# A change to a kernel

A Trainium2 kernel in raw Bass. Each change is traced through the code before it is run; then its result is given, and at the end why.

## The inputs

From the reference program:

~~~python
D_MODEL = 1024
BATCH = 1
SEQ = 256
DEPTH = 1
ATTN_HEADS = 8
HEAD_DIM = D_MODEL // 16
ATTN_WIDTH = ATTN_HEADS * HEAD_DIM
ROPE_DIM = HEAD_DIM // 4
ROPE_THETA = 500000.0
MOBA_BLOCK = 256
MOBA_TOP_K = 3
QUERY_CHUNK = 64
POOL_WINDOWS = (2, 4, 8, 16)
POOL_GROUPS = len(POOL_WINDOWS)
POOL_WIDTH = D_MODEL // 2
POOL_GROUP_DIM = POOL_WIDTH // POOL_GROUPS
N_BRANCHES = 2
IN_WIDTH = 3 * ATTN_WIDTH + POOL_WIDTH + N_BRANCHES * D_MODEL
D_FF = 2816
CONV_WIDTH = 3
EPS = 1e-6
NEG_INF = -1e30
DEPTH_2 = 2
MLA_HEADS = 8
MLA_NOPE = 64
MLA_ROPE = 32
MLA_V = 64
Q_LORA = 384
KV_LORA = 256
ROPE_BASE = 10000.0
DSA_HEADS = 8
DSA_DIM = 64
IDX_HEADS = 8
IDX_DIM = 32
TOPK_MAX = 256
D_MIX = MLA_HEADS * MLA_V + DSA_HEADS * DSA_DIM
N_EXPERTS = 16
N_GROUPS = 4
EXPERTS_PER_GROUP = N_EXPERTS // N_GROUPS
TOP_K_EXPERTS = 2
GROUP_SCORE_K = 2
D_FF_EXPERT = 512
ALPHA = (2.0 * DEPTH_2) ** 0.25
BETA = (8.0 * DEPTH_2) ** -0.25
Q_BLOCK = 128
LN_EPS = 1e-5
RMS_EPS = 1e-6
def setup_inputs(seed=0):
    out = dict(first_inputs(seed))
    for name, value in second_inputs(seed + 1).items():
        if name != "x":
            out[name + "_2"] = value
    return out
def setup_inputs(seed=0):
    import zlib
    import numpy as np
    out = dict(_drawn_inputs(seed))
    spreads = {}
    factors = {'norm_mix_g': 3.395,
     'q_norm_g': 8.0,
     'k_norm_g': 8.0,
     'norm_ffn_g': 2.992,
     'conv_b': 3.099,
     'q_norm_g_2': 8.0,
     'kv_norm_g_2': 8.0,
     'router_bias_2': 4.12}
    for name, (base, spread) in spreads.items():
        noise = np.random.default_rng([zlib.crc32(name.encode()), seed]).standard_normal(out[name].shape)
        drawn = base * np.exp(spread * noise) if base else spread * noise
        out[name] = __import__('jax').numpy.asarray(drawn.astype(out[name].dtype))
    for name, factor in factors.items():
        out[name] = (out[name] * factor).astype(out[name].dtype)
    return out
~~~

## The kernel

This version passes the check below. Parts that the changes do not touch are left out, as marked.

~~~python
from contextlib import ExitStack
import numpy as np
import concourse.bass as bass
from concourse import mybir
F32 = mybir.dt.float32
F32R = mybir.dt.float32r
BF16 = mybir.dt.bfloat16
ACT = mybir.ActivationFunctionType
ALU = mybir.AluOpType
AX = mybir.AxisListType
P = 128
SEQ, D = 256, 1024
HALVES = SEQ // P
DC = D // P
HEADS, HD = 8, 64
# ... lines 16 to 26 left out
QC, KVC = Q_LORA // P, KV_LORA // P
ROPE2 = KR // 2
MLA_D = HD + KR
IDX_HEADS, IDX_D = 8, 32
# ... lines 31 to 40 left out
EXPERTS, EGROUPS, EPG, TOP_E = 16, 4, 4, 2
# ... lines 42 to 54 left out
RING = 3
SLAB = 2048
FM_BANKS = 4
S_QK, S_VU, S_GATE, S_BA, S_BP, S_OUT = 0, 4, 8, 16, 18, 20
# ... lines 59 to 67 left out
DQ_WIDTH = WIDTH // 2
# ... lines 69 to 92 left out
V_G1 = 0
# ... lines 94 to 132 left out
    for half in range(HALVES):
        q = half * P + np.arange(P)
        at = half * SEQ
# ... lines 136 to 157 left out
    both = np.stack([gain, shift]).astype(np.float32)
# ... lines 159 to 161 left out
class Waits:
    def __init__(self, eng, sems):
        self.eng, self.sems, self.count = eng, sems, {}
    def next(self, name, k=1):
        self.count[name] = self.count.get(name, 0) + k
        self.eng.wait_ge(self.sems[name], self.count[name])
    def skip(self, name, k=1):
        self.count[name] = self.count.get(name, 0) + k
    def upto(self, name, n):
        if n > 0:
            self.eng.wait_ge(self.sems[name], n)
def build(nc, A, out):
    ctx = ExitStack()
    with ctx:
        def sb(name, shape, dt=F32):
            return ctx.enter_context(nc.sbuf_tensor(name, shape, dt))
        S = {name: ctx.enter_context(nc.semaphore(name)) for name in SEMAPHORES}
        bank = [ctx.enter_context(nc.psum_tensor(f"bank{i}", [P, 512], F32)) for i in range(8)]
# ... lines 180 to 188 left out
        xs = sb("xs", [P, DC, 2 * SEQ], F32R)
        raw = sb("raw", [P, RING, SLAB])
# ... lines 191 to 193 left out
        with nc.sbuf_tensor("marks", [P, P + 2], BF16) as marks, \
                nc.sbuf_tensor("picked", [P, HALVES * EXPERTS], BF16) as picked:
            pass
        value = sb("value", [P, HALVES, WIDTH])
        with nc.sbuf_tensor("q_r", [P, SLAB], F32R) as q_r, nc.sbuf_tensor("k_r", [P, SLAB], F32R) as k_r:
# ... lines 199 to 201 left out
        with nc.sbuf_tensor("router_gb", [P, 2, DC, EXPERTS], F32) as router_gb:
# ... lines 203 to 206 left out
        with nc.sbuf_tensor("attention_slot", [P, SLAB], F32) as attention_slot:
            pass
        logit = sb("logit", [P, 2, SEQ])
# ... lines 210 to 219 left out
        with nc.sbuf_tensor("hi", [P, RING, SLAB], F32R) as hi, \
                nc.sbuf_tensor("lo", [P, RING, SLAB], F32R) as lo, \
                nc.sbuf_tensor("act_r", [P, 2 * 2 * 2 * SEQ], F32R) as act_r, \
                nc.sbuf_tensor("gates", [P, 2 * DC, SEQ], F32) as gates:
            pass
        with nc.sbuf_tensor("rings", [P, 2 * RING, SLAB], F32), nc.sbuf_tensor("x_t", [P, DC, SEQ], F32) as x_t:
# ... lines 226 to 233 left out
        with nc.sbuf_tensor("low_x", [P, QC + KVC, 2 * SEQ], F32R) as low_x:
# ... lines 235 to 239 left out
        before, one = marks[:, 0:P], marks[:, P:P + 1]
# ... lines 241 to 260 left out
        T_DQ, T_DK, T_IK, T_IQ = 0, 4, 6, 10
        sparse_t = gates[:, 0:12, :]
# ... lines 263 to 293 left out
        def slab_of(tile, n, k):
            return lambda width: tile[:, n % RING, 0:k * width].rearrange("p (k n) -> p k n", k=k)
# ... lines 296 to 308 left out
        def high(n):
            return q_r[:] if apart_from_ring(n) else hi[:, n % RING, :]
        def low(n):
            return k_r[:] if apart_from_ring(n) else lo[:, n % RING, :]
# ... lines 313 to 318 left out
        def wait_raw(eng, n, j=None, per=0):
            eng.wait_ge(S[f"raw_in{n % RING}"], 16 * count(n // RING + 1, j, per // RING))
# ... lines 321 to 335 left out
            return more
        def fm_bank(n, low=False):
            return bank[(0 if low else 8 - FM_BANKS) + n % FM_BANKS]
        TURN_B = (5, 2, 3, 4)
# ... lines 340 to 346 stand in the diff
        N_STEPS = 2 * HEADS + 3
        def gate_groups_by(step):
            beside = (N_GATE - GATES_ALONE) * GATE_GROUPS - GROUPS_AHEAD - GROUPS_BEHIND
            return GATES_ALONE * GATE_GROUPS + GROUPS_AHEAD + beside * (step + 1) // N_STEPS
        def heads_of(i, part):
            at = part * SEQ
            if i < 2:
                return xs[:, 2 * i:2 * i + 2, at:at + SEQ], bank[6 + i][:].rearrange("p (c t) -> p c t", c=2)
            at += (i - 2) * P
            return xs[:, 4:8, at:at + P], bank[2 + i][:].rearrange("p (c t) -> p c t", c=4)
# ... lines 357 to 360 left out
        def prob_bias(i, keys):
            return spare[:, (i % 4) * SEQ:(i % 4) * SEQ + keys]
# ... lines 363 to 365 left out
        def _(sp):
            def load(n, src, j=None, per=0):
                k, width = src.shape[1], src.shape[2]
                if j is not None or n >= RING:
                    sp.wait_ge(S["lo_done"], count(n - RING + 1, j, per))
                dst = raw[:, n % RING, 0:k * width].rearrange("p (k n) -> p k n", k=k)
# ... lines 372 to 402 left out
            for layer in range(LAYERS):
# ... lines 404 to 423 left out
                def moe_load(m, src):
# ... lines 425 to 431 left out
                    elif m < ATTENTION_SLOT:
                        sp.wait_ge(S["lo_done"], b + L_O + 2 + m - RAW_SLOT)
# ... lines 434 to 475 left out
        def _(pool):
# ... lines 477 to 486 left out
            def slab_low(n, size=SLAB):
                wait_slab(pool, "lo_done", n - 1)
                wait_slab(pool, "hi_done", n)
# ... lines 490 to 493 left out
                ins.then_inc(S["lo_done"], 1)
            spare4 = spare.rearrange("p (i n) -> p i n", i=4)
            def rotate(x1, x2, tmp, shape):
# ... lines 497 to 500 left out
                nc.gpsimd.tensor_tensor(x1, tmp(0), tmp(1), ALU.subtract).then_inc(S["rope_summed"], 1)
# ... lines 502 to 509 left out
            for layer in range(LAYERS):
# ... lines 511 to 538 left out
                for v in range(4):
                    nc.gpsimd.tensor_copy(stage[:, :, 2 + v, IDX_D * v:IDX_D * (v + 1)],
                                          proj[:, :, AT_IK:AT_IK + IDX_D]).then_inc(S["staged"], 1)
# ... lines 542 to 565 left out
        def _(act):
            w = Waits(act, S)
            split = [0]
            def split_hi(n, j=None, per=0, size=SLAB):
                wait_raw(act, n, j, per)
                wait_slot(act, "slab_used", n, j, per)
                nc.scalar.copy(high(n)[:, 0:size], raw[:, n % RING, 0:size]).then_inc(S["hi_done"], 1)
            def split_quarter(n, i):
# ... lines 574 to 578 left out
                if i == 3:
                    ins.then_inc(S["hi_done"], 1)
# ... lines 581 to 593 left out
            def first_params():
                loads = [(rows[V_G1:V_BG, :], A["norm_mix_g"][0].rearrange("(c p) -> c p", p=P)),
# ... lines 596 to 619 left out
                    nc.scalar.activation(scratch(i), src, ACT.Square, accum_out=stat[:, 0, i:i + 1])\
                        .then_inc(S["squares_summed"], 1)
            def centred_squares(i):
                w.next("ln_mean_step", 2)
# ... lines 624 to 630 stand in the diff
                    src = fm_bank(fm[0], low)[:, 0:k * SEQ].rearrange("p (c t) -> p c t", c=k)
                    if gain is None:
                        nc.scalar.copy(to[:, b:b + k, 0:SEQ], src).then_inc(S["fm_hi"], 1)
                    else:
                        for c in range(k):
# ... lines 636 to 641 stand in the diff
                def exps(i):
                    act.wait_ge(S["logits"], base + i + 1)
                    w.upto("flipped", base + i - 1)
                    keys = P * (i // HEADS + 1)
                    nc.scalar.activation(prob[:, i % 2, 0:keys], logit[:, i % 2, 0:keys], ACT.Exp,
                                         bias=row_min[:, i:i + 1], scale=-1.0,
                                         accum_out=row_sum[:, i:i + 1]).then_inc(S["probs"], 1)
                def turned(i):
                    act.wait_ge(S["flipped"], base + i + 1)
                    w.upto("weighted", base + i - 1)
                    nk = i // HEADS + 1
                    nc.scalar.copy(prob_t[:, i % 2, 0:nk, :],
# ... lines 654 to 663 left out
            def save_half(n, name, saves):
                wait_slab(act, "slab_used", n)
                for dst, src in saves:
                    nc.scalar.copy(dst, src).then_inc(S[name], 1)
            first_params()
            squares([x[:, i, :] for i in range(HALVES)], lambda i: xn[:, i, :],
                    after=lambda i: act.wait_ge(S[f"x_in{i}"], 16))
# ... lines 671 to 682 stand in the diff
            save_half(S_QK + 3, "qk_saved0", [(qk[:, 0, 512 * i:512 * (i + 1)], bank[i][:]) for i in range(2)])
            splits_to(S_VU + 2)
            table_params()
# ... lines 686 to 688 left out
            nc.scalar.copy(conv[:].rearrange("p t c -> p (t c)"), bank[3][:, 0:(TAPS + 1) * 2 * FFC])\
# ... lines 690 to 704 left out
            for i in range(2):
                nc.scalar.copy(pooled[:, 2 * i:2 * i + 2, :],
# ... lines 707 to 725 left out
            for g in range(GROUPS):
                nc.scalar.activation(xs[:, 4 + g, 0:SEQ], bank[6 + g // 2][:, (g % 2) * SEQ:(g % 2 + 1) * SEQ],
                                     ACT.Copy, scale=vec[:, V_PS + g:V_PS + g + 1]).then_inc(S["mixed_hi"], 1)
# ... lines 729 to 734 left out
            for i in range(4):
                w.next("ab_summed")
                nc.scalar.copy(xs[:, 2 * i:2 * i + 2, 0:SEQ], mix[:, 2 * i:2 * i + 2, :]).then_inc(S["mixed_hi"], 1)
# ... lines 738 to 746 left out
            def ffn_step(n, par, j, jj=None):
                first = jj is None
                split_hi(n + 2, jj, 6)
                for side in (0, 1):
# ... lines 751 to 753 left out
                    for c in range(2):
                        at = j * 2 + side * FFC + c
                        nc.scalar.activation(y[:, side, c, :], bank[side][:, c * SEQ:(c + 1) * SEQ], ACT.Identity,
                                             bias=conv[:, TAPS, bass.ds(at, 1)],
                                             scale=conv[:, 2, bass.ds(at, 1)]).then_inc(S["tap2"], 1)
# ... lines 759 to 765 left out
                nc.scalar.copy(act_s[:, par, :, 0:SEQ], y[:, 1, :, :]).then_inc(S["act_hi"], 1)
# ... lines 767 to 770 left out
            split[0] = S_BLOCK2 + 1
            splits_to(S_BLOCK2 + L_IN + 1)
            earlier = None
            for layer in range(LAYERS):
                b = layer_base(layer)
                feature_major(DC)
# ... lines 777 to 791 left out
                def turned_b(at):
                    act.wait_ge(S["turned_b"], 4 * layer + at + 1)
                    nc.scalar.copy(sparse_t[:, 2 * TURN_B[at]:2 * TURN_B[at] + 2, :],
                                   bank[6][:].rearrange("p (c t) -> p c t", c=2)).then_inc(S["copied_even"], 1)
# ... lines 796 to 804 stand in the diff
                                bank[QUP_BANKS[i]][:, 0:4 * MLA_D].rearrange("p (h d) -> p h d", h=4))])
                feature_major(QC + KVC, lambda c: V_QA + QC * layer + c if c < QC else V_KVA + KVC * layer + c - QC,
                              low=True, to=low_x)
                w.next("gain_sums")
                nc.scalar.copy(route[:, 4, :], bank[6][:, sums_at]).then_inc(S["copied_even"], 1)
# ... lines 810 to 815 left out
                for i in range(N_IDX):
                    idx_relu(i)
# ... lines 818 to 821 left out
                    if i + 1 == IDX_AFTER_UK:
                        save_half(b + L_UK, "kv_saved0",
                                  [(k_up[:, 0, :, 0:HD], bank[0][:].rearrange("p (h d) -> p h d", h=HEADS))])
                    if i + 1 == IDX_AFTER_UV:
                        save_half(b + L_UV, "kv_saved0", [(value[:, 0, :], bank[4][:])])
                for i in range(4):
                    w.next("turned_a")
                    nc.scalar.copy(q_t[:, 2 * i:2 * i + 2, :], q_turned(i)[:].rearrange("p (c t) -> p c t", c=2))\
                        .then_inc(S["copied_q"], 1)
                    w.skip("turned_a")
                def sparse_queries(i):
                    wait_slab(act, "slab_used", b + L_DQ + i)
                    nc.scalar.copy(sparse_t[:, T_DQ + 2 * i:T_DQ + 2 * i + 2, :],
                                   bank[6 + i][:].rearrange("p (c t) -> p c t", c=2)).then_inc(S["copied_even"], 1)
# ... lines 836 to 844 left out
                def heads_high(i):
                    act.wait_ge(S["heads_turned"], 4 * layer + i + 1)
                    dst, src = heads_of(i, 0)
                    nc.scalar.copy(dst, src).then_inc(S["heads_high"], 1)
# ... lines 849 to 863 left out
                def turned_even(half, c):
                    act.wait_ge(S["x_turned"], 8 * layer + 4 * half + 2 * c + 1)
                    dst, src = turned_rows(half, 2 * c)
                    nc.scalar.copy(dst, src).then_inc(S["x_turned_even"], 1)
# ... lines 868 to 873 left out
                def rows_high(half):
                    act.wait_ge(S["rstd_ready"], ROOTS_EARLIER + ROOTS_PER_LAYER * layer + 2 + half)
                    w.next("ln_centred", 2)
                    for i in range(2):
                        nc.scalar.activation(row_chunks(0, half, i), x_chunks(half, i), ACT.Copy,
                                             scale=stat[:, 2, half:half + 1]).then_inc(S["rows_hi"], 1)
# ... lines 880 to 893 left out
                nc.scalar.activation(route[:, 0, :], route[:, 5, :], ACT.Exp, scale=-1.0).then_inc(S["router_exp"], 1)
# ... lines 895 to 897 left out
                def with_gains(dst, src, chunk):
                    gain, shift = (columns[:, layer, 1, g, chunk:chunk + 1] for g in range(2))
# ... lines 900 to 965 left out
        def _(dve):
            w = Waits(dve, S)
            split = [0]
            tt = nc.vector.tensor_tensor
            def split_lo(n, j=None, per=0, size=SLAB):
                wait_slab(dve, "hi_done", n, j, per)
                tt(low(n)[:, 0:size], raw[:, n % RING, 0:size], high(n)[:, 0:size].bitcast(F32),
                   ALU.subtract).then_inc(S["lo_done"], 1)
            def splits_to(n):
                while split[0] <= min(n, S_END - 1):
                    m = split[0]
# ... lines 977 to 984 left out
                    split[0] += 1
            def mean_square(parts, eps, signals):
                if signals:
                    w.next("squares_summed", signals)
                for i, (at, k, n) in enumerate(parts):
                    ins = nc.vector.tensor_scalar(stat[:, 1, at:at + k], stat[:, 0, at:at + k], 1.0 / n, eps,
                                                  ALU.mult, ALU.add)
# ... lines 992 to 998 stand in the diff
                    src = fm_bank(fm[0], low)[:, 0:k * SEQ].rearrange("p (c t) -> p c t", c=k)
                    if gain is None:
                        tt(to[:, b:b + k, SEQ:2 * SEQ], src, to[:, b:b + k, 0:SEQ].bitcast(F32), ALU.subtract)\
                            .then_inc(S["fm_lo"], 1)
                    else:
                        for c in range(k):
                            ins = nc.vector.scalar_tensor_tensor(
                                out=to[:, b + c, SEQ:2 * SEQ], in0=src[:, c, :],
                                scalar=vec[:, gain(b + c):gain(b + c) + 1],
# ... lines 1008 to 1013 stand in the diff
                    tt(tmp(dst), a, t, ALU.mult).then_inc(S["rope_products"], 1)
                w.next("rope_products", 4)
                tt(x1, tmp(0), tmp(1), ALU.subtract).then_inc(S["rope_summed"], 1)
                tt(x2, tmp(2), tmp(3), ALU.add).then_inc(S["rope_summed"], 1)
            units = [0]
            def attention(scale, col, sparse=False, before=None, after=None, at_end=None, save_later=False):
                base = units[0]
                def logits(i):
                    half, h = divmod(i, HEADS)
                    keys = P * (half + 1)
                    m = mask[:, half, 0:keys]
                    if sparse:
                        m = prob_bias(i, keys)
                        w.upto("logits", base + i - 3)
                        nc.vector.scalar_tensor_tensor(out=m, in0=dist[:, half, 0:keys],
                                                       scalar=SLOPES[h] / scale, in1=sel_score[:, half, 0:keys],
# ... lines 1030 to 1032 left out
                    w.upto("probs", base + i - 1)
                    nc.vector.tensor_tensor_reduce(logit[:, i % 2, 0:keys], bank[i % 2][:, 0:keys], m, -scale, 3e38,
# ... lines 1035 to 1063 left out
            def router():
# ... lines 1065 to 1079 left out
                tt(route_pairs[1], other, own, ALU.is_equal).then_inc(S["compared"], 1)
                tt(route_pairs[0], other, own, ALU.is_gt).then_inc(S["compared"], 1)
# ... lines 1082 to 1085 left out
                tt(sums[:, :, 4:6], v[:, :, 0:EPG:2], v[:, :, 1:EPG:2], ALU.add).then_inc(S["vector_step"], 1)
# ... lines 1087 to 1107 left out
            def counted_place():
# ... lines 1109 to 1114 left out
                tt(place, route[:, 4, :], bank[3][:, 0:HALVES * EXPERTS], ALU.add).then_inc(S["vector_step"], 1)
# ... lines 1116 to 1158 left out
            def experts(layer, earlier):
# ... lines 1160 to 1175 left out
                def gated(e):
# ... lines 1177 to 1179 left out
                    tt(act_out(act_e), by_slab(bank[e % 2][SLOTS:P, :]), by_slab(silu_e), ALU.mult).then_inc(S["moe_act_gated"], 1)
# ... lines 1181 to 1202 left out
                for f in (1, 3):
                    moe_wait(dve, layer, "moe_gathered", f + 1)
                    for c in range(2):
                        gain, shift = (columns[:, layer, 1, g, 2 * f + c:2 * f + c + 1] for g in range(2))
# ... lines 1207 to 1228 left out
                def late_expert(e, t):
# ... lines 1230 to 1233 left out
                    for half in range(HALVES):
                        own = place[:, bass.ds(e + EXPERTS * half, 1)].broadcast_to([P, SLOTS])
                        tt(one_hot[:, 0, half, 0, :], iota, own, ALU.is_equal).then_inc(S["late_own"], 1)
                    dve.wait_ge(S["late_own"], t * (2 * HALVES) + 2 * HALVES)
                    for half in range(HALVES):
                        share = route[:, 0, bass.ds(e + EXPERTS * half, 1)].unsqueeze(1).broadcast_to([P, 2, SLOTS])
                        tt(hot_gate[:, 0, half, :].rearrange("p (v s) -> p v s", v=2),
# ... lines 1241 to 1243 left out
                    tt(act_out(act_e), by_slab(bank[1][SLOTS:P, :]), by_slab(silu_e), ALU.mult).then_inc(S["late_gated"], 1)
# ... lines 1245 to 1251 left out
                split[0] += 1
# ... lines 1253 to 1256 left out
            for i in range(HALVES):
                w.next("rstd_ready")
                nc.vector.tensor_scalar(xn[:, i, :], x[:, i, :], stat[:, 2, i:i + 1], None, ALU.mult)\
# ... lines 1260 to 1271 stand in the diff
            w.next("qk_saved1", 2)
            qk_heads = qk.rearrange("p a (h d) -> p (a h) d", d=HD)
            sq = xn[:].rearrange("p a (h d) -> p (a h) d", d=HD)
            n_rows = HALVES * 2 * HEADS
            tt(sq, qk_heads, qk_heads, ALU.mult).then_inc(S["qk_summed"], 1)
# ... lines 1277 to 1283 left out
            tt(qk_heads, qk_heads, stat[:, 2, 0:n_rows].unsqueeze(2).broadcast_to([P, n_rows, HD]), ALU.mult)\
# ... lines 1285 to 1288 left out
            for i in range(2):
# ... lines 1290 to 1292 left out
                gain = head_gain[:, i, :].unsqueeze(1).unsqueeze(1).broadcast_to([P, HALVES, HEADS, HD])
                tt(part, part, gain, ALU.mult).then_inc(S["qk_summed"], 1)
# ... lines 1295 to 1306 left out
            for b in range(2):
                dve.wait_ge(S["pairs_turned"], 3 + b)
                src = bank[4 + b][:].rearrange("p (c t) -> p c t", c=2)
                for odd in range(2):
                    part = slice(HD * odd, HD * (odd + 1))
                    first = 4 * b + odd
                    nc.vector.tensor_copy(k_t[part, first:first + 3:2, :], src[part]).then_inc(S["keys_copied"], 1)
# ... lines 1314 to 1321 left out
            for g in range(GROUPS):
                nc.vector.scalar_tensor_tensor(
                    out=xs[:, 4 + g, SEQ:2 * SEQ], in0=bank[6 + g // 2][:, (g % 2) * SEQ:(g % 2 + 1) * SEQ],
                    scalar=vec[:, V_PS + g:V_PS + g + 1], in1=xs[:, 4 + g, 0:SEQ].bitcast(F32),
                    op0=ALU.mult, op1=ALU.subtract).then_inc(S["mixed_lo"], 1)
# ... lines 1327 to 1332 left out
            def mixed_low(i):
                w.next("mixed_hi")
                tt(xs[:, 2 * i:2 * i + 2, SEQ:2 * SEQ], mix[:, 2 * i:2 * i + 2, :],
                   xs[:, 2 * i:2 * i + 2, 0:SEQ].bitcast(F32), ALU.subtract).then_inc(S["mixed_lo"], 1)
            w.next("gated", 4)
            for i in range(4):
# ... lines 1339 to 1347 left out
                tt(mix[:, 2 * i:2 * i + 2, :], mix[:, 2 * i:2 * i + 2, :], part, ALU.add).then_inc(S["ab_summed"], 1)
            mixed_low(3)
            splits_to(S_FFN)
            def add_to_x(first, half, last):
                for i in range(2):
# ... lines 1353 to 1357 left out
                    tt(part, part, bank[first + 2 * half + i][:], ALU.add).then_inc(S["x_updated"], 1)
# ... lines 1359 to 1375 left out
            def ffn_step(n, par, j, jj=None):
                first = jj is None
# ... lines 1378 to 1396 left out
                tt(y[:, 1, :, :], y[:, 0, :, :], y[:, 1, :, :], ALU.mult).then_inc(S["act_ready"], 1)
# ... lines 1398 to 1411 left out
            for layer in range(LAYERS):
                b = layer_base(layer)
                feature_major(DC)
# ... lines 1415 to 1430 left out
                def turned_b(at):
                    dve.wait_ge(S["turned_b"], 4 * layer + at + 1)
                    nc.vector.tensor_copy(sparse_t[:, 2 * TURN_B[at]:2 * TURN_B[at] + 2, :],
                                          bank[7][:].rearrange("p (c t) -> p c t", c=2)).then_inc(S["copied_odd"], 1)
                score = sel_score
                def idx_add(i):
                    half, h = divmod(i, IDX_HEADS)
                    keys = P * (half + 1)
                    dst = score[:, half, 0:keys]
# ... lines 1440 to 1449 stand in the diff
                    save_half(b + L_QUP + i, "qup_saved1",
                              [(q_up[:, 1, 4 * i:4 * i + 4, 0:MLA_D],
                                bank[QUP_BANKS[i] + 1][:, 0:4 * MLA_D].rearrange("p (h d) -> p h d", h=4))])
                feature_major(QC + KVC, lambda c: V_QA + QC * layer + c if c < QC else V_KVA + KVC * layer + c - QC,
                              low=True, to=low_x)
# ... lines 1455 to 1461 left out
                def causal(half):
                    dst = score[:, half, 0:P * (half + 1)]
                    tt(dst, dst, mask[:, half, 0:P * (half + 1)], ALU.add).then_inc(S["idx_masked"], 1)
                for i in range(N_IDX):
# ... lines 1466 to 1470 left out
                    if i + 1 == IDX_AFTER_UK:
                        save_half(b + L_UK, "kv_saved1",
                                  [(k_up[:, 1, :, 0:HD], bank[1][:].rearrange("p (h d) -> p h d", h=HEADS))])
                    if i + 1 == IDX_AFTER_UV:
                        save_half(b + L_UV, "kv_saved1", [(value[:, 1, :], bank[5][:])])
# ... lines 1476 to 1493 left out
                def selection():
                    w.next("vector_step")
                    for half in range(HALVES):
                        keys = P * (half + 1)
# ... lines 1498 to 1500 left out
                    for half in range(HALVES):
                        keys = P * (half + 1)
# ... lines 1503 to 1507 left out
                def heads_low(i):
                    w.next("heads_high")
                    dst, src = heads_of(i, 1)
                    tt(dst, src, heads_of(i, 0)[0].bitcast(F32), ALU.subtract).then_inc(S["heads_low"], 1)
# ... lines 1512 to 1536 left out
                def variance(half):
# ... lines 1538 to 1540 left out
                    apart, rest = stat[:, 1, 10 + half:11 + half], stat[:, 1, 12 + half:13 + half]
# ... lines 1542 to 1629 left out
                if layer + 1 < LAYERS:
                    wait_slab(dve, "lo_done", b + PER_LAYER)
        @block.tensor
        def _(pe):
            w = Waits(pe, S)
            mm = nc.tensor.matmul
# ... lines 1636 to 1646 left out
            def feature_major(chunks, src, ahead=DC, low=False):
                first = fm[0]
                turned = [ahead]
                for b in range(0, min(chunks, ahead), 2):
                    turn_pair(b, chunks, src, low)
                def chunk_there(c):
                    if c % 2 == 0:
                        if c + ahead == turned[0] < chunks:
                            turn_pair(turned[0], chunks, src, low)
                            turned[0] += 2
                        w.upto("fm_lo", first + c // 2 + 1)
                return chunk_there
# ... lines 1659 to 1671 left out
            def feature_major_by_half(src, there):
                first = fm[0]
                w.upto("fm_lo", first)
                for half in range(HALVES):
                    for c in range(DC):
                        there(half, c)
                        at = (c % 2) * SEQ + half * P
                        ins = turn(fm_bank(first + c // 2)[:, at:at + P], src(c, half))
# ... lines 1680 to 1682 left out
                def chunk_there(c):
                    if c % 2 == 0:
                        w.upto("fm_lo", first + c // 2 + 1)
                return chunk_there
            def products(out_, lhs_hi, lhs_lo, rhs_hi, rhs_lo, first, last):
                mm(out_, lhs_hi, rhs_hi, start=first, stop=False)
# ... lines 1689 to 1695 stand in the diff
                    first, last = open_ and kk == 0, close and kk == slabs * k_per - 1
                    at = half * P
                    a_hi = lhs[:, chunk + kk, at:at + P]
                    a_lo = lhs[:, chunk + kk, SEQ + at:SEQ + at + P]
                    for i, width in enumerate(widths):
                        if columns not in (None, i):
                            continue
                        c0 = sum(widths[:i])
                        ins = products(banks[half][i][:, 0:width], a_hi, a_lo, wh[:, k, c0:c0 + width],
                                       wl[:, k, c0:c0 + width], first, last)
# ... lines 1706 to 1712 stand in the diff
                            ins = chunk_products(s, k, half)
                            if k == k_per - 1 and half == HALVES - 1:
                                ins.then_inc(S["slab_used"], 1)
                            if between:
                                between()
                if apart:
                    last = [(s, k) for s in range(slabs - apart, slabs) for k in range(k_per)]
                    for s, k in last:
                        if k == 0:
                            wait_slab(pe, "lo_done", n + s, j, per)
                        if ready:
                            ready(chunk + s * k_per + k)
                        ins = chunk_products(s, k, 0)
                    ins.then_inc(S["half_out"], 1)
                    for s, k in last:
                        ins = chunk_products(s, k, 1, columns=0)
                    ins.then_inc(S["left_out"], 1)
                    for s, k in last:
                        ins = chunk_products(s, k, 1, columns=1)
                        if k == k_per - 1:
                            ins.then_inc(S["slab_used"], 1)
            def feature_slab(n, k_chunks, columns, banks, chunk=0, j=None, per=0, ready=None):
                wait_slab(pe, "lo_done", n, j, per)
                wh, wl = (slab_of(t, n, k_chunks)(columns) for t in (hi, lo))
                for c in range(columns // P):
                    dst = banks[c // 2][:, (c % 2) * SEQ:(c % 2 + 1) * SEQ]
                    for k in range(k_chunks):
                        if ready and c == 0:
                            ready(chunk + k)
                        x_hi, x_lo = xs[:, chunk + k, 0:SEQ], xs[:, chunk + k, SEQ:2 * SEQ]
                        col = slice(c * P, (c + 1) * P)
# ... lines 1744 to 1748 left out
            def attention(q, k, v, beside=None):
                base, n = units[0], 2 * HEADS
                def score(i):
# ... lines 1752 to 1754 left out
                    keys = P * (half + 1)
# ... lines 1756 to 1764 left out
                def weigh(i):
                    half, h = divmod(i, HEADS)
                    pe.wait_ge(S["probs_turned"], base + i + 1)
                    for c in range(half + 1):
                        ins = mm(bank[4 + half][:, h * HD:(h + 1) * HD], prob_t[:, i % 2, c, :], v(h, c),
                                 start=c == 0, stop=c == half)
                    ins.then_inc(S["weighted"], 1)
                for i in range(n + 3):
# ... lines 1773 to 1778 left out
                    if beside:
                        beside(i)
                units[0] += n
            halves4 = [[bank[0], bank[1]], [bank[2], bank[3]]]
            acc = [[bank[4], bank[5]], [bank[6], bank[7]]]
            def busy(n, to):
                for _ in range(n):
                    mm(to[:], zeros[:], zeros[:, 0:1].broadcast_to([P, 512]), start=True, stop=True)
            def open_acc():
                for half in range(HALVES):
                    for i in range(2):
                        mm(acc[half][i][:], zeros[:], zeros[:, 0:1].broadcast_to([P, 512]), start=True, stop=False)
            pe.wait_ge(S["fills_set"], 2)
            busy(14, bank[1])
            w.next("first_in", 16 * N_FIRST)
# ... lines 1794 to 1800 stand in the diff
            pe.wait_ge(S["conv_in"], 16 * N_CONV)
            for t in range(TAPS + 1):
                ins = turn(bank[3][:, t * 2 * FFC:(t + 1) * 2 * FFC], conv_rows[:, t, :])
            ins.then_inc(S["turned_params"], 1)
# ... lines 1805 to 1808 left out
            for g in range(GROUPS):
                dst = bank[4 + g // 2][:, (g % 2) * SEQ:(g % 2 + 1) * SEQ]
                for half in range(HALVES):
                    ins = mm(dst, vu[:, half, WIDTH + g * P:WIDTH + (g + 1) * P], band[:, g, half, :],
# ... lines 1813 to 1817 left out
            for b in range(4):
                for c in range(2):
                    for half in range(HALVES):
                        at = c * SEQ + half * P
                        col = (2 * b + c) * P
                        ins = turn(bank[(6, 7, 4, 5)[b]][:, at:at + P], qk[:, half, col:col + P])
# ... lines 1824 to 1826 left out
            def gates_to(n):
                while gate_group[0] < n:
                    i, part = divmod(gate_group[0], GATE_GROUPS)
                    c, k = divmod(part, DC)
                    if part == 0:
                        wait_slab(pe, "lo_done", S_GATE + i)
                        if i >= GATES_ALONE + 2:
                            pe.wait_ge(S["gates_saved"], 2 * (i - 1))
                    wh, wl = (slab_of(t, S_GATE + i, DC)(256)[:, k, c * P:(c + 1) * P] for t in (hi, lo))
# ... lines 1836 to 1848 left out
            attention(lambda h, half: q_t[:, h // 2, half * P:(half + 1) * P],
                      lambda h: k_t[:, h, :],
                      lambda h, c: vu[:, c, h * HD:(h + 1) * HD],
                      beside=lambda i: gates_to(gate_groups_by(i)))
            gates_to(N_GATE * GATE_GROUPS - GROUPS_LAST)
            w.next("heads_saved", 2)
            fm_chunk = feature_major(4, lambda c, half: xn[:, half, c * P:(c + 1) * P], ahead=4)
# ... lines 1856 to 1871 left out
            fm_chunk = feature_major_by_half(lambda c, half: xn[:, half, c * P:(c + 1) * P], normed_columns)
            pe.wait_ge(S["fills_set"], 4)
            def down(n, par, j, jj=None, last=False):
                pe.wait_ge(S["act_lo"], j)
                token_major(n, 1, 2, [512, 512], acc, lhs=act_s[:, par], j=jj, per=6, open_=False, close=last,
                            apart=int(last))
# ... lines 1878 to 1891 left out
            for layer in range(LAYERS):
                b = layer_base(layer)
                if layer:
                    fm_chunk = feature_major_by_half(lambda c, half: x[:, half, c * P:(c + 1) * P],
                                                     by_columns(HALVES * (layer - 1)))
                else:
                    w.next("x_updated", 8)
                    fm_chunk = feature_major(DC, lambda c, half: x[:, half, c * P:(c + 1) * P], ahead=4)
                token_major(b + L_IN, 2, IN_CHUNKS[0], [IN_WIDTH] * 2, halves4, ready=fm_chunk, close=False)
                token_major(b + L_IN + 2, 1, IN_CHUNKS[2], [IN_WIDTH] * 2, halves4, chunk=DC - IN_CHUNKS[2], ready=fm_chunk,
                            open_=False)
                token_major(b + L_IN_B, 2, DC // 2, [IN_B_WIDTH], [[bank[6]], [bank[7]]])
                w.next("normed", 2 * HALVES)
                fm_chunk = feature_major(QC + KVC, lambda c, half: xn[:, half, c * P:(c + 1) * P], ahead=4, low=True)
                def sparse_src(c, half):
                    if c < T_IQ:
                        return stage[:, half, c - T_DK, :]
                    return proj[:, half, AT_IQ + (c - T_IQ) * P:AT_IQ + (c - T_IQ + 1) * P]
                def turn_b(at):
                    w.upto(("copied_even", "copied_odd")[at % 2], (5 * layer + 1, 2 * layer)[at % 2] + at // 2)
                    for c in range(2):
                        for half in range(HALVES):
                            col = c * SEQ + half * P
                            ins = turn(bank[6 + at % 2][:, col:col + P], sparse_src(2 * TURN_B[at] + c, half))
# ... lines 1916 to 1923 left out
                def idx_score():
                    i = scored[0]
                    scored[0] += 1
                    if i == 0:
                        w.next("copied_even", 3)
# ... lines 1929 to 1937 stand in the diff
                w.next("pads_zero", 2)
                for k in range(DC):
                    ins = mm(bank[6][:, sums_at].rearrange("p (g e) -> p g e", g=2), const[:, C_ONE:C_ONE + 1].broadcast_to([P, P]),
# ... lines 1941 to 1943 left out
                token_major(b + L_QUP, 1, QC, [4 * MLA_D], qup[0], lhs=low_x, ready=fm_chunk, between=qup_first)
# ... lines 1945 to 1947 left out
                token_major(b + L_QUP + 1, 1, QC, [4 * MLA_D], qup[1], lhs=low_x, between=idx_score)
                token_major(b + L_UK, 1, KVC, [WIDTH], [[bank[0]], [bank[1]]], chunk=QC, lhs=low_x, between=idx_score)
                w.next("qup_saved0")
                w.next("qup_saved1")
                token_major(b + L_UV, 1, KVC, [WIDTH], [[bank[4]], [bank[5]]], chunk=QC, lhs=low_x, between=idx_score)
                while scored[0] < N_IDX:
                    idx_score()
                for name in ("qup_saved0", "qup_saved1", "kv_saved0", "kv_saved1"):
# ... lines 1956 to 1964 stand in the diff
                        asked[0] += 1
                        n = b + L_DQ + s
                        if at == 0:
                            wait_slab(pe, "lo_done", n)
                        wh, wl = (slab_of(t, n, DC)(DQ_WIDTH)[:, k, c * P:(c + 1) * P] for t in (hi, lo))
                        ins = products(bank[6 + s][:, c * SEQ:(c + 1) * SEQ], wh, wl, xs[:, k, 0:SEQ], xs[:, k, SEQ:2 * SEQ],
                                       k == 0, k == DC - 1)
                        if at == 2 * DC - 1:
                            ins.then_inc(S["slab_used"], 1)
                for i in range(4):
                    for src, to, copied in ((q_up, q_turned(i), "copied_q"), (k_up, k_turned(i), "copied_k")):
                        w.upto(copied, 4 * layer + i - 1 if i else 0)
                        for c in range(2):
                            for half in range(HALVES):
                                at = c * SEQ + half * P
                                ins = turn(to[:, at:at + P], src[:, half, 2 * i + c, :])
                        ins.then_inc(S["turned_a"], 1)
                    sparse_queries(GROUPS_BY_TURN[i])
                w.next("kv_saved0")
                w.next("kv_saved1")
                w.next("copied_q", 4)
                w.next("copied_k", 4)
# ... lines 1987 to 1993 stand in the diff
                    for k in range(4 * c, 4 * c + 4):
                        ins = turn(bank[2 + k // 2][:, SEQ * half + (k % 2) * P:SEQ * half + (k % 2 + 1) * P], x[:, half, k * P:(k + 1) * P])
                        if k % 2:
                            ins.then_inc(S["x_turned"], 1)
                def router_products(half, c):
                    for k in range(4 * c, 4 * c + 4):
                        if k % 2 == 0:
                            w.next("x_turned_odd" if k % 4 else "x_turned_even")
                        ins = mm(bank[6 + half][:, 0:EXPERTS], x_t[:, k, half * P:(half + 1) * P],
# ... lines 2003 to 2005 left out
                def out_groups(half, first, end):
                    for g in range(first, end):
# ... lines 2008 to 2018 left out
                        if half == 0 and g % 4 == 0:
                            wait_slab(pe, "lo_done", n)
# ... lines 2021 to 2024 left out
                        wh, wl = (t.rearrange("p (k n) -> p k n", k=2)[:, k, 512 * i:512 * (i + 1)] for t in (high(n), low(n)))
# ... lines 2026 to 2034 left out
                def turn_heads(i):
                    for at, (c, half) in enumerate([(2 * i + c, half) for c in range(2) for half in range(HALVES)] if i < 2
                                                   else [(4 + c, i - 2) for c in range(4)]):
                        to = bank[6 + i if i < 2 else 2 + i]
# ... lines 2039 to 2076 left out
                first, second = (picked[:, EXPERTS * half:EXPERTS * (half + 1)] for half in range(HALVES))
# ... lines 2078 to 2260 left out
~~~

## The check

Each version is built for the chip and then run in the instruction-level simulator with its race detector on. The run must end, and the outputs must be finite and agree with the reference within bounds. A version can fail by a data race, a semaphore race, a deadlock, NaN or inf, wrong values, a read of memory that it has not written, or a refusal by the build. The simulator fills memory that was never written with NaN and refuses most reads of bytes that still belong to an earlier tile.

## Change 1, to the kernel above

~~~diff
--- before.py
+++ after.py
@@ -340,7 +340,11 @@
         QUP_BANKS = (4, 2)
         IDX_AFTER_QUP, IDX_AFTER_UK, IDX_AFTER_UV = 6, 10, 14
         N_IDX = HALVES * IDX_HEADS
-        GROUPS_BY_TURN = (0, 0, 3, 6)
+        GROUPS_BY_TURN = (0, 4, 10, 16)
+        IDX_RING = 4
+        def idx_at(i, keys):
+            col = (i % IDX_RING // 2) * SEQ
+            return bank[6 + i % 2][:, col:col + keys]
         N_GATE, GATE_GROUPS = 8, 2 * DC
         GATES_ALONE = 2
         GROUPS_AHEAD, GROUPS_BEHIND, GROUPS_LAST = 10, 10, 6
@@ -624,7 +628,7 @@
                 nc.scalar.activation(flat[:, i * D:(i + 1) * D], x[:, i, :], ACT.Square, bias=stat[:, 1, 2 + i:3 + i],
                                      accum_out=stat[:, 0, 4 + i:5 + i]).then_inc(S["squares_summed"], 1)
             fm = [0]
-            def feature_major(chunks, gain=None, low=False, to=xs):
+            def feature_major(chunks, gain=None, low=False, to=xs, after_first=None):
                 for b in range(0, chunks, 2):
                     k = min(2, chunks - b)
                     w.next("fm_turned")
@@ -636,6 +640,8 @@
                             nc.scalar.activation(to[:, b + c, 0:SEQ], src[:, c, :], ACT.Copy,
                                                  scale=vec[:, gain(b + c):gain(b + c) + 1]).then_inc(S["fm_hi"], 1)
                     fm[0] += 1
+                    if b == 0 and after_first:
+                        after_first()
             units = [0]
             def attention(after=None):
                 base = units[0]
@@ -671,12 +677,13 @@
             w.next("turned_params")
             nc.scalar.copy(vec[:], bank[0][:, 0:V_N]).then_inc(S["params_copied"], 1)
             w.next("params_copied")
-            wait_raw(act, S_QK)
             first = slice(0, SLAB // 2), slice(SLAB // 2, SLAB)
-            for part, name in zip(first, ("first_high", "hi_done")):
-                nc.scalar.copy(high(S_QK)[:, part], raw[:, S_QK, part]).then_inc(S[name], 1)
-            split[0] += 1
-            feature_major(DC, lambda c: V_G1 + c)
+            def first_slab():
+                wait_raw(act, S_QK)
+                for part, name in zip(first, ("first_high", "hi_done")):
+                    nc.scalar.copy(high(S_QK)[:, part], raw[:, S_QK, part]).then_inc(S[name], 1)
+                split[0] += 1
+            feature_major(DC, lambda c: V_G1 + c, after_first=first_slab)
             splits_to(S_QK + 2)
             gain_params()
             splits_to(S_QK + 5)
@@ -796,9 +803,8 @@
                 def idx_relu(i):
                     keys = P * (i // IDX_HEADS + 1)
                     act.wait_ge(S["idx_scores"], N_IDX * layer + i + 1)
-                    w.upto("idx_added", N_IDX * layer + i - 1)
-                    nc.scalar.activation(logit[:, i % 2, 0:keys], bank[6 + i % 2][:, 0:keys], ACT.Relu,
-                                         scale=IDX_D ** -0.5).then_inc(S["idx_relu"], 1)
+                    at = idx_at(i, keys)
+                    nc.scalar.activation(at, at, ACT.Relu, scale=IDX_D ** -0.5).then_inc(S["idx_relu"], 1)
                 def save_qup(i):
                     save_half(b + L_QUP + i, "qup_saved0",
                               [(q_up[:, 0, 4 * i:4 * i + 4, 0:MLA_D],
@@ -992,7 +998,7 @@
                     if i == len(parts) - 1:
                         ins.then_inc(S["mean_square"], 1)
             fm = [0]
-            def feature_major(chunks, gain=None, low=False, to=xs):
+            def feature_major(chunks, gain=None, low=False, to=xs, after_first=None):
                 for b in range(0, chunks, 2):
                     k = min(2, chunks - b)
                     w.next("fm_hi", 1 if gain is None else k)
@@ -1008,6 +1014,8 @@
                                 in1=to[:, b + c, 0:SEQ].bitcast(F32), op0=ALU.mult, op1=ALU.subtract)
                         ins.then_inc(S["fm_lo"], 1)
                     fm[0] += 1
+                    if b == 0 and after_first:
+                        after_first()
             def rotate(x1, x2, c, s, tmp, shape, step="rope"):
                 c, s = (t.unsqueeze(2).broadcast_to(shape) for t in (c, s))
                 for dst, a, t in ((0, x1, c), (1, x2, s), (2, x2, c), (3, x1, s)):
@@ -1260,12 +1268,13 @@
                     .then_inc(S["normed"], 1)
             w.next("params_copied")
             first = slice(0, SLAB // 2), slice(SLAB // 2, SLAB)
-            for part, name in zip(first, ("first_high", "hi_done")):
-                dve.wait_ge(S[name], 1)
-                ins = tt(low(S_QK)[:, part], raw[:, S_QK, part], high(S_QK)[:, part].bitcast(F32), ALU.subtract)
-            ins.then_inc(S["lo_done"], 1)
-            split[0] += 1
-            feature_major(DC, lambda c: V_G1 + c)
+            def first_slab():
+                for part, high_there, low_there in zip(first, ("first_high", "hi_done"), ("first_high", "lo_done")):
+                    dve.wait_ge(S[high_there], 1)
+                    tt(low(S_QK)[:, part], raw[:, S_QK, part], high(S_QK)[:, part].bitcast(F32), ALU.subtract)\
+                        .then_inc(S[low_there], 1)
+                split[0] += 1
+            feature_major(DC, lambda c: V_G1 + c, after_first=first_slab)
             splits_to(S_QK + 5)
             save_half(S_QK + 3, "qk_saved1", [(qk[:, 1, 512 * i:512 * (i + 1)], bank[2 + i][:]) for i in range(2)])
             w.next("qk_saved0", 2)
@@ -1440,10 +1449,10 @@
                     w.next("idx_relu")
                     weight = idx_w[:, half, h:h + 1]
                     if h == 0:
-                        nc.vector.tensor_scalar(dst, logit[:, i % 2, 0:keys], weight, None, ALU.mult)\
+                        nc.vector.tensor_scalar(dst, idx_at(i, keys), weight, None, ALU.mult)\
                             .then_inc(S["idx_added"], 1)
                     else:
-                        nc.vector.scalar_tensor_tensor(out=dst, in0=logit[:, i % 2, 0:keys], scalar=weight, in1=dst,
+                        nc.vector.scalar_tensor_tensor(out=dst, in0=idx_at(i, keys), scalar=weight, in1=dst,
                                                        op0=ALU.mult, op1=ALU.add).then_inc(S["idx_added"], 1)
                     w.next("idx_added")
                 def save_qup(i):
@@ -1689,7 +1698,7 @@
                 mm(out_, lhs_lo, rhs_hi, start=False, stop=False)
                 return mm(out_, lhs_hi, rhs_lo, start=False, stop=last)
             def token_major(n, slabs, k_per, widths, banks, chunk=0, lhs=xs, j=None, per=0, open_=True, close=True,
-                            ready=None, between=None, apart=0):
+                            ready=None, between=None, apart=0, k_from=0):
                 def chunk_products(s, k, half, columns=None):
                     kk = s * k_per + k
                     wh, wl = (slab_of(t, n + s, k_per)(sum(widths)) for t in (hi, lo))
@@ -1706,7 +1715,7 @@
                     return ins
                 for s in range(slabs - apart):
                     wait_slab(pe, "lo_done", n + s, j, per)
-                    for k in range(k_per):
+                    for k in range(0 if s else k_from, k_per):
                         if ready:
                             ready(chunk + s * k_per + k)
                         for half in range(HALVES):
@@ -1794,7 +1803,17 @@
             turn(bank[0][:, 0:V_N], rows).then_inc(S["turned_params"], 1)
             busy(3, bank[1])
             fm_chunk = feature_major_by_half(lambda c, half: xn[:, half, c * P:(c + 1) * P], normed_half)
-            token_major(S_QK, 4, 2, [512, 512], halves4, ready=fm_chunk)
+            wh, wl = (slab_of(t, S_QK, 2)(1024) for t in (hi, lo))
+            places = [(half, i) for half in range(HALVES) for i in range(2)]
+            pe.wait_ge(S["first_high"], 1)
+            fm_chunk(0)
+            for half, i in places:
+                for at in (half * P, SEQ + half * P):
+                    mm(halves4[half][i][:], xs[:, 0, at:at + P], wh[:, 0, 512 * i:512 * (i + 1)], start=at < SEQ, stop=False)
+            pe.wait_ge(S["first_high"], 2)
+            for half, i in places:
+                mm(halves4[half][i][:], xs[:, 0, half * P:half * P + P], wl[:, 0, 512 * i:512 * (i + 1)], start=False, stop=False)
+            token_major(S_QK, 4, 2, [512, 512], halves4, ready=fm_chunk, open_=False, k_from=1)
             token_major(S_VU, 4, 2, [512, 512], acc)
             w.next("qk_saved0", 2)
             w.next("qk_saved1", 2)
@@ -1929,9 +1948,9 @@
                         w.next("copied_odd", 2)
                     half, h = divmod(i, IDX_HEADS)
                     keys = P * (half + 1)
-                    if i >= 2:
-                        pe.wait_ge(S["idx_relu"], N_IDX * layer + i - 1)
-                    mm(bank[6 + i % 2][:, 0:keys], sparse_t[:, T_IQ + h // 4, half * P:(half + 1) * P],
+                    if i >= IDX_RING:
+                        pe.wait_ge(S["idx_added"], N_IDX * layer + i + 1 - IDX_RING)
+                    mm(idx_at(i, keys), sparse_t[:, T_IQ + h // 4, half * P:(half + 1) * P],
                        sparse_t[:, T_IK + h % 4, 0:keys], start=True, stop=True).then_inc(S["idx_scores"], 1)
                 w.next("in_saved0", 3)
                 w.next("in_saved1", 3)
@@ -1956,9 +1975,10 @@
                     w.next(name)
                 pe.wait_ge(S["rope_summed"], 2 + 4 * (layer + 1))
                 w.next("kr_spread")
-                w.next("idx_relu", N_IDX)
                 asked = [0]
                 def sparse_queries(groups_by):
+                    if groups_by and not asked[0]:
+                        w.upto("idx_added", N_IDX * (layer + 1))
                     while asked[0] < groups_by:
                         s, at = divmod(asked[0], 2 * DC)
                         c, k = divmod(at, DC)
@@ -1987,7 +2007,7 @@
                 attention(lambda h, half: q_t[:, h, half * P:(half + 1) * P],
                           lambda h: k_t[:, h, :],
                           lambda h, c: value[:, c, h * HD:(h + 1) * HD],
-                          beside=lambda i: sparse_queries(6 + 26 * i // 17 if i < 17 else 2 * 2 * DC))
+                          beside=lambda i: sparse_queries(2 * DC + 2 * DC * i // 17 if i < 17 else 2 * 2 * DC))
                 w.next("copied_even")
                 def turn_x(half, c):
                     pe.wait_ge(S["ln_added"], 8 * layer + 2 * half + c + 1)
~~~

### Trace

1. The diff in order.
   - Constants: `GROUPS_BY_TURN` becomes (0,4,10,16). `IDX_RING = 4` and `idx_at` place index score i in `bank[6 + i % 2]`, column 0 or 256.
   - ACT and DVE `feature_major` gain an `after_first` hook.
   - ACT and DVE first-slab splits move into that hook. DVE now also increments `first_high`.
   - `idx_relu` works in place in PSUM, with no `idx_added` wait. `idx_add` reads `idx_at`.
   - `token_major` gains `k_from`. PE opens slab S_QK by hand, waiting on `first_high` 1 and 2.
   - PE `idx_score` waits on `idx_added` instead of `idx_relu`.
   - `w.next("idx_relu", N_IDX)` becomes `w.upto("idx_added", ...)` inside `sparse_queries`. The `beside` schedule becomes 16 + 16*i//17.

2. First slab, semaphore `first_high`. ACT increments it to 1 after the first high half. DVE waits `first_high` >= 1, writes the first low half and increments it to 2. Can DVE's increment satisfy PE's wait for 1 before ACT's? No: `dve.wait_ge(S[high_there], 1)` puts it after ACT's. PE's wait for 2 therefore needs both. DVE's second part waits `hi_done` 1 and raises `lo_done` to 1, so later slab counts are unchanged.

3. First slab, possible cycle. PE runs `feature_major_by_half`, which turns all eight chunks into banks 4 to 7 before it waits for `first_high`. ACT takes `fm_turned`, makes two high copies, then splits the slab. DVE waits two `fm_hi`, writes the low parts, increments `fm_lo`, then splits. Neither engine needs a product from PE first. ACT still executes `wait_raw(act, S_QK)` before touching raw, and DVE reads raw only after ACT's signal.

4. First slab, arithmetic. `slab_of(t, S_QK, 2)(1024)` gives k=0 as columns 0:1024, which is exactly `slice(0, SLAB // 2)`. Half 0 uses xs columns 0:128 (start True) and 256:384 (start False). Half 1 uses 128:256 (128 < 256, start True) and 384:512 (start False). The third product is xs high times `wl` after `first_high` 2. Each of the four banks thus gets one opening and the three products of `products`. `token_major(..., open_=False, k_from=1)` then does kk=1 to 7 with `first` False, and kk=7 closes. `range(0 if s else k_from, k_per)` skips k=0 only for s=0. `slab_used` still comes at k=1, half 1.

5. Does chunk 0 arrive before its use? `fm_chunk(0)` waits `fm_lo` first+1, covering chunks 0 and 1, so the odd `ready(1)` needs no wait. Bank 0 held the turned parameters. ACT copied them to `vec` before its `first_high` increment and waited `params_copied`, so PE's overwrite is ordered after that read.

6. Index ring, addresses. i=0 goes to bank 6 col 0, i=1 to bank 7 col 0, i=2 to bank 6 col 256, i=3 to bank 7 col 256, and i=4 to bank 6 col 0 again. Keys are 128 or 256, so each slot ends at column 256 or 512, inside the bank. PE at i=4 waits `idx_added` >= 1, which is add 0 complete. At i=9 it waits 6, so add 5 is complete; 5 and 9 share a slot. At i=15 it waits 12, so add 11 is complete. DVE reads after `w.next("idx_relu")`, and ACT after `idx_scores`. Every byte reuse is ordered. The dropped ACT wait guarded `logit`, no longer written here.

7. Start of a layer. Scores 0 to 3 have no `idx_added` wait. Bank 6 previously held `sums_at` and turned data, and the i=0 branch does `w.next("copied_even", 3)`: two even turns plus the route copy. Bank 7 has `w.next("copied_odd", 2)`. Wherever `sums_at` lies, its reader has finished.

8. Operand legality. The in-place ACTIVATE reads and writes fp32 in PSUM, a 4-byte dtype. `scalar_tensor_tensor` has one tensor input in PSUM and one in SBUF, within the VectorE rule. Single start/stop matmuls accumulate nothing, so clearing the bank's written bits loses no sum.

9. Can accesses meet in one bank? Yes. At i=2 PE may write bank 6 col 256 while ACT's relu 0 works on bank 6 col 0. At i=4 it may write col 0 while relu 2 or add 2 uses col 256. ACT's relu 2 can also run beside DVE's add 0 in bank 6. The Trainium skill (PSUM page) calls any two engines on one bank and quadrant at once a collision on the chip, disjoint columns included. The old wait `idx_relu >= i - 1` kept PE off relu i-2; the new one does not. Whether the simulator flags disjoint columns is the question.

10. Evidence in the code that passes: ACT reads `bank[6 + g // 2]` for g=1 right after signalling `mixed_hi` for g=0, and DVE then reads the other half of the same bank. Nothing printed orders those two, so disjoint columns read by two engines are accepted. That does not settle a write beside a read; it leaves a real risk.

11. Deadlock over the new index wait. Before, score i waited relu i-2, and that relu itself waited `idx_added` >= i-3. The new wait is exactly `idx_added` >= i-3, already implied by the old chain. Saves after 6, 10 and 14 adds face no stronger demand.

12. `sparse_queries`. With groups 0 it does nothing; at turn 1 (groups 4) `asked[0]` is 0, so `w.upto("idx_added", 16*(layer+1))` precedes the first write of bank 6. DVE's adds stand before its key copies. Do the turns use banks 6 or 7? Turn 3 was already issued after queries had begun in bank 6, those queries followed turn 2 with no wait for its copy, and `w.upto(copied, 4*layer+i-1)` shows two alternating places, so the turns keep off bank 6. At turn 3 groups reach 16, filling bank 6 and raising `slab_used`.

13. Earlier demand on slabs. L_DQ is now needed after turn 1 rather than turn 2. ACT's printed turn loop contains no split, so its high split precedes the loop. DVE's lines there are left out. In attention, group 17 is reached at i=2 (16+32//17), where the old formula reached it at i=8 (6+208//17=18). PE so needs `lo_done` of L_DQ+1 six steps earlier. The ACT and GpSimd lines that split it are left out; a split tied to a later unit would deadlock. By i=17 the limit is 32 as before. Nothing printed makes a cycle.

14. Weighing. Byte ordering, counts and arithmetic close throughout. The riskiest new access is PE, ACT and DVE sharing banks 6 and 7: byte reuse is closed by `pe.wait_ge(S["idx_added"], N_IDX * layer + i + 1 - IDX_RING)`, while bank-level exclusion is not closed. Second is the unseen split of L_DQ+1. The forecast is a pass, with a bank conflict as the leading alternative.

Verdict before the run: it passes the check (chance of passing: 64 in 100).

### Result

The version failed with a data race.

~~~text
PsumBankConflict: PSUM bank conflict (core 0): Activation READ(bank6) and the earlier PE WRITE(bank6) both use PSUM bank 6, partitions 0-31, and nothing orders them: the earlier instruction is PE instruction #2566 and engine Activation is only synchronized with PE instructions through #2558.
Prior Instruction I-6613 :  PE Matmult out=[dt.float32@bank6_set+256:[[512, 128], [1, 128]]] in=[dt.float32@gates_set+2048:[[4096, 128], [1, 128]], dt.float32@gates_set+2560:[[4096, 128], [1, 128]]] start_tensor_calc=True stop_tensor_calc=True tile_size=(128, 128) tile_position=(0, 0)  update:S[idx_scores]++1
Current Instruction I-1481 : ACT Activation wait:S[idx_scores]>=1 out=[dt.float32@bank6_set:[[512, 128], [1, 128]]] in=[dt.float32@bank6_set:[[512, 128], [1, 128]], 0, 0.1767766952966369, 0] func=ActivationFunctionType.Relu  update:S[idx_relu]++1
~~~

## Trying a fix

Step 9 found it: score 2 goes to `bank6_set+256` (PE #2566), while ACT's relu 0, waiting `S[idx_scores]>=1`, is synchronized only through #2558. A repair must exclude engines by bank: scores paired in one bank, with relus, adds and reuse each waiting for the whole pair before them.

~~~diff
--- before.py
+++ after.py
@@ -344,6 +344,6 @@
         IDX_RING = 4
         def idx_at(i, keys):
-            col = (i % IDX_RING // 2) * SEQ
-            return bank[6 + i % 2][:, col:col + keys]
+            col = (i % 2) * SEQ
+            return bank[6 + i % IDX_RING // 2][:, col:col + keys]
         N_GATE, GATE_GROUPS = 8, 2 * DC
         GATES_ALONE = 2
@@ -803,5 +803,5 @@
                 def idx_relu(i):
                     keys = P * (i // IDX_HEADS + 1)
-                    act.wait_ge(S["idx_scores"], N_IDX * layer + i + 1)
+                    act.wait_ge(S["idx_scores"], N_IDX * layer + 2 * (i // 2) + 2)
                     at = idx_at(i, keys)
                     nc.scalar.activation(at, at, ACT.Relu, scale=IDX_D ** -0.5).then_inc(S["idx_relu"], 1)
@@ -1447,5 +1447,6 @@
                     keys = P * (half + 1)
                     dst = score[:, half, 0:keys]
-                    w.next("idx_relu")
+                    if i % 2 == 0:
+                        w.next("idx_relu", 2)
                     weight = idx_w[:, half, h:h + 1]
                     if h == 0:
@@ -1950,5 +1951,5 @@
                     keys = P * (half + 1)
                     if i >= IDX_RING:
-                        pe.wait_ge(S["idx_added"], N_IDX * layer + i + 1 - IDX_RING)
+                        pe.wait_ge(S["idx_added"], N_IDX * layer + 2 * (i // 2) + 2 - IDX_RING)
                     mm(idx_at(i, keys), sparse_t[:, T_IQ + h // 4, half * P:(half + 1) * P],
                        sparse_t[:, T_IK + h % 4, 0:keys], start=True, stop=True).then_inc(S["idx_scores"], 1)
~~~

Scores 0 and 1 share bank 6, scores 2 and 3 bank 7. ACT starts after both scores, DVE after both relus, and PE returns at score 4 only after two adds, so each bank has one engine at a time. Saves after 6, 10 and 14 fall between pairs, so the coarser waits should form no cycle. The left-out split of L_DQ+1 and the unseen turn banks could still hide a second fault. Chance of passing: 72 in 100.

The patched version passed the check.

The run confirms that pairing scores per bank orders PE, ACT and DVE there, and that the coarser waits form no cycle; the patched version was not run on a chip. The patch cures the fault and keeps the ring of four and the in-place relu. It gives up a relu beside the second score of its pair, and an add beside that pair's second relu. The feared `L_DQ+1` split raised nothing. The change's other hunks passed with it, none tested alone.

## Why change 1 failed

The deciding rule is in the Trainium skill's PSUM page: two engines on one bank and quadrant must be ordered, whatever the columns. The kernel before the change had `pe.wait_ge(S["idx_relu"], N_IDX * layer + i - 1)` from `i >= 2`, so a score waited for the last relu on its bank.

A chip would be harmed if the accesses overlap in time: the page measures a TensorE write against a ScalarE read or write at disjoint columns as `PSUM_COLLISION`, with wrong or dropped data.

The trace in hindsight. Step 9 found the pair of accesses and the lost wait, and cited the rule that condemns it, yet asked "Whether the simulator flags disjoint columns is the question". Step 10 then went wrong. It took the reads of `bank[6 + g // 2]` as evidence that the checker accepts disjoint columns, because "Nothing printed orders those two". Absence from the printed lines is not absence of a wait, and the page counts reads against reads as collisions too. DVE's loop there has no wait inside it, yet each trip reads the high copy that ACT wrote for its group, so the wait for all four copies must stand in the left-out lines before the loop, and it orders DVE's reads after ACT's.

The old kernel does not settle the question either: its score `i` wrote column 0 of the bank, the same bytes that relu `i - 2` read, so its `idx_relu` wait was needed for the bytes alone. The better evidence was the rule itself: the check runs with a race detector on, so accesses that the skill page says must be ordered were a likely fault. Step 14 then called bank-level exclusion "not closed" and still forecast a pass.

Step 6 is right only for bytes. The counts in steps 11 and 13 recount correctly. Step 11's implication holds against a deadlock, but it runs one way only: every score from 2 on lost its direct `idx_relu` wait, and the new guard gave scores 2 and 3 nothing in its place.

The second suspicion, the earlier demand for `L_DQ+1`, remains in the patched version, where `GROUPS_BY_TURN` and the `beside` formula are as the change left them, and it raised no fault there.

To carry over. When a ring of PSUM slots is packed two to a bank, or a wait between engines is relaxed, check order per bank and quadrant for every pair of engines, starting with the first trips that the new guard exempts. Disjoint columns keep the bytes apart and do not order the bank.
